# A change to a kernel

A Trainium2 kernel in raw Bass for eight cores. Each change is traced through the code before it is run; then its result is given, and at the end why.

## The inputs

From the reference program:

~~~python
D_MODEL = 1024
BATCH = 1
SEQ = 1024
DEPTH = 1
SSM_EXPAND = 2
SSM_D_INNER = SSM_EXPAND * D_MODEL
SSM_HEAD_DIM = 64
SSM_HEADS = SSM_D_INNER // SSM_HEAD_DIM
SSM_GROUPS = 8
SSM_STATE = 128
SSM_CONV = 4
SSM_CHUNK = 256
SSM_XBC = SSM_D_INNER + 2 * SSM_GROUPS * SSM_STATE
SC_WIDTH = D_MODEL
SC_CONV = 3
D_IN_PROJ = SSM_D_INNER + SSM_XBC + SSM_HEADS + 4 * SC_WIDTH
SPLIT_Z = SSM_D_INNER
SPLIT_XBC = SPLIT_Z + SSM_XBC
SPLIT_DT = SPLIT_XBC + SSM_HEADS
SPLIT_SCB = SPLIT_DT + SC_WIDTH
SPLIT_SCC = SPLIT_SCB + SC_WIDTH
SPLIT_SCX = SPLIT_SCC + SC_WIDTH
N_BRANCH = 2
DN_ALPHA = (2 * DEPTH) ** 0.25
DN_BETA = (8 * DEPTH) ** -0.25
LN_EPS = 1e-5
RMS_EPS = 1e-5
DT_MIN = 1e-3
DT_MAX = 1e-1
kernel_name = "hybrid_ssd_shortconv_gated_merge"
_drawn_inputs = setup_inputs
def setup_inputs(seed: int = 0) -> dict:
    key = jax.random.key(seed)
    ks = jax.random.split(key, 20)
    f32 = jnp.float32
    nrm = lambda k, shape, sc: jax.random.normal(k, shape, f32) * sc
    u_dt = jax.random.uniform(ks[7], (DEPTH, SSM_HEADS), f32)
    dt0 = jnp.exp(u_dt * (math.log(DT_MAX) - math.log(DT_MIN)) + math.log(DT_MIN))
    dt_bias = dt0 + jnp.log(-jnp.expm1(-dt0))
    return {
        "x": nrm(ks[0], (BATCH, SEQ, D_MODEL), 1.0),
        "c": nrm(ks[1], (BATCH, D_MODEL), 1.0),
        "w_mod": nrm(ks[2], (DEPTH, D_MODEL, 3 * D_MODEL), 0.5 * D_MODEL ** -0.5),
        "b_mod": nrm(ks[3], (DEPTH, 3 * D_MODEL), 0.01),
        "w_in": nrm(ks[4], (DEPTH, D_MODEL, D_IN_PROJ), D_MODEL ** -0.5),
        "conv_ssm_w": nrm(ks[5], (DEPTH, SSM_CONV, SSM_XBC), SSM_CONV ** -0.5),
        "conv_ssm_b": nrm(ks[6], (DEPTH, SSM_XBC), 0.01),
        "dt_bias": dt_bias,
        "a_log": jnp.log(jax.random.uniform(ks[8], (DEPTH, SSM_HEADS), f32, 1.0, 16.0)),
        "d_skip": 1.0 + nrm(ks[9], (DEPTH, SSM_HEADS), 0.1),
        "ssm_norm_w": 1.0 + nrm(ks[10], (DEPTH, SSM_D_INNER), 0.1),
        "conv_sc_w": nrm(ks[11], (DEPTH, SC_CONV, SC_WIDTH), SC_CONV ** -0.5),
        "w_branch_a": nrm(ks[12], (DEPTH, SSM_D_INNER, D_MODEL), DN_BETA * SSM_D_INNER ** -0.5),
        "w_branch_b": nrm(ks[13], (DEPTH, SC_WIDTH, D_MODEL), DN_BETA * SC_WIDTH ** -0.5),
        "w_gate": nrm(ks[14], (DEPTH, D_MODEL, N_BRANCH * D_MODEL), D_MODEL ** -0.5),
        "b_gate": nrm(ks[15], (DEPTH, N_BRANCH * D_MODEL), 0.01),
        "w_out": nrm(ks[16], (DEPTH, D_MODEL, D_MODEL), DN_BETA * D_MODEL ** -0.5),
        "ln_g": 1.0 + nrm(ks[17], (DEPTH, D_MODEL), 0.1),
        "ln_b": nrm(ks[18], (DEPTH, D_MODEL), 0.01),
    }
def setup_inputs(seed=0):
    import zlib
    import numpy as np
    out = dict(_drawn_inputs(seed))
    spreads = {}
    factors = {'b_mod': 8.0,
     'conv_ssm_b': 8.0,
     'd_skip': 8.0,
     'ssm_norm_w': 6.386,
     'b_gate': 30.065,
     'ln_b': 5.848}
    for name, (base, spread) in spreads.items():
        noise = np.random.default_rng([zlib.crc32(name.encode()), seed]).standard_normal(out[name].shape)
        drawn = base * np.exp(spread * noise) if base else spread * noise
        out[name] = __import__('jax').numpy.asarray(drawn.astype(out[name].dtype))
    for name, factor in factors.items():
        out[name] = (out[name] * factor).astype(out[name].dtype)
    return out
~~~

## The kernel

This version passes the check below. Parts that the changes do not touch are left out, as marked.

~~~python
import numpy as np
import concourse.bass as bass
from concourse import mybir
F32 = mybir.dt.float32
F32R = mybir.dt.float32r
ALU = mybir.AluOpType
ACT = mybir.ActivationFunctionType
N_CORES = 8
P = 128
SEQ = 1024
D = 1024
KT = D // P
CH = SEQ // P
OWN = SEQ - P
HALF = 512
INNER = 2 * D
GROUPS = 8
GW = INNER // GROUPS
HEADS = 32
HPG = HEADS // GROUPS
HD = INNER // HEADS
HALO = 4
WIN = P + HALO
LN_EPS = 1e-5
RMS_EPS = 1e-5
ALPHA = 2.0 ** 0.25
X_COL = INNER
B_COL = X_COL + INNER
C_COL = B_COL + GROUPS * P
DT_COL = C_COL + GROUPS * P
SCB_COL = DT_COL + HEADS
SCC_COL = SCB_COL + D
SCX_COL = SCC_COL + D
SCG_COL = SCX_COL + D
CONV_W = 0
CONV_B = CONV_W + 4 * 32
SC_W = CONV_B + 32
B_MOD = SC_W + 3 * 8
NORM_W = B_MOD + 16
C_VEC = NORM_W + 16
MASK = C_VEC + 8
N_PAR = MASK + CH
R_DTB, R_ALOG, R_DSKIP, R_GATE = 0, HEADS, 2 * HEADS, 3 * HEADS
R_MOD = R_GATE + 2 * D
R_LNG = R_MOD + D
R_LNB = R_LNG + D
R_C = R_LNB + D
N_ROWS = R_C + D
RAW, RING = 3, 5
TAIL_RAW = 4
AHEAD = RING - 1
CV = 2
X_BY_SCALAR = 6
MOD_RING = 2
WIN_RING = 3
LO_PARTS = 2
LO_COLS = HALF // LO_PARTS
def schedule():
# ... lines 59 to 65 left out
        21: ([("WA", 10), ("C", 7)], [("SCX", 7), ("WA", 11)]), 22: ([], [("GT", 1)]),
    }
    gate_mods = {5: (0,), 7: (1,), 8: (2,), 10: (3,), 11: (4,), 13: (5,), 14: (6,), 16: (7,), 17: (8,)}
    between = {16: [("qT", 0)], 19: [("gate", 0)], 22: [("qT", 1)]}
    jobs = [("first", 0), ("lo", ("P", 2, 0)), ("tap", 0), ("tap", 1),
            ("conv", 0), ("dt", 0), ("conv", 1), ("P", 2), ("dtT", 0), ("Q", 2), ("T", 0),
            ("tap", 2), ("C", 0), ("decay", 0), ("SCC", 0), ("hi", ("P", 3, 0)),
            ("conv", 2), ("Z", 0), ("T", 1), ("SCX", 0)]
    for i in range(3, 3 * GROUPS - 1):
        g, r = divmod(i, 3)
        jobs += [("P", i)] + (between.get(i, []) if r else [("A", g - 1)]) + [("Q", i), ("T", i - 1), ("tap", i)]
        jobs += own[i][0] + [("conv", i)] + own[i][1]
        jobs += [("mod", m) for m in gate_mods.get(i, ())] + [(("state", "y", "yT")[r], g - 1)]
        jobs += [("rms", g - 1)] if r == 2 else []
    i, g = 3 * GROUPS - 1, GROUPS - 1
    jobs += [("P", i), ("rms", g - 1), ("yT", g - 1), ("Q", i), ("tap", i), ("conv", i), ("hi", ("WA", 2 * g - 1, 0)),
             ("T", i - 1), ("WA", 2 * g - 2), ("GT", 0), ("T", i), ("A", g), ("WA", 2 * g - 1),
             ("state", g), ("WB", 0), ("y", g), ("WB", 1), ("yT", g), ("WB", 2), ("rms", g), ("WA", 2 * g), ("mix", 0),
             ("WB", 3), ("mT", 0), ("WA", 2 * g + 1), ("mix", 1), ("WO", 0), ("mT", 1), ("WO", 2), ("WO", 1), ("WO", 3)]
    return jobs
WINDOWS = ("C", "SCC", "SCX")
N_UNITS = {"first": 2, "P": 1, "Z": 4, "SG": 4, "SB": 4, "GT": 4,
           "WB": 2, "WA": 1, "WO": 2}
WHOLE = ("WB", "WO")
N_TFILLS = {"dt": 2, "dtT": 1, "decay": 1, "T": 2, "A": 1, "state": 1, "y": 1, "yT": 1, "qT": 1, "mT": 1, "gate": 2}
N_OFILLS = {"C": 1, "SCC": 1, "SCX": 1, "Z": 1, "SG": 1, "SB": 1, "GT": 1, "WB": 1, "WA": 1, "WO": 1}
def numbered():
    unit, tfill, ofill = {}, {}, {}
    n = t = o = 0
    for job in schedule():
        unit[job], tfill[job], ofill[job] = n, t, o
        n += N_UNITS.get(job[0], 0)
        t += N_TFILLS.get(job[0], 0)
        if job[0] in ("WB", "WO") and job[1] % 2:
            ofill[job] = ofill[(job[0], job[1] - 1)]
        else:
            o += N_OFILLS.get(job[0], 0)
    return unit, tfill, ofill, n
def tile_kind(i):
    return divmod(i, 3)
def conv_tile(i):
    g, r = tile_kind(i)
    return 16 + g if r == 0 else 2 * g + r - 1
def build(nc, x, par_in, rows_in, w_mod, w_mod_gate, w_dt, w_units, w_windows, out):
    jobs = schedule()
    unit, tfill, ofill, n_units = numbered()
    vector_units = [unit[(i[0], i[1])] + i[2] for kind, i in jobs if kind == "lo"]
    whole_units = [unit[job] + k for job in jobs if job[0] in WHOLE for k in range(N_UNITS[job[0]])]
    def lo_by_vector(n):
        return n in vector_units
    def slot_before(n):
        return max(m for m in range(n % RING, n, RING) if m not in whole_units)
    def split_count(n):
        return sum(m not in whole_units for m in range(n + 1))
    def lo_value(n):
        return sum(lo_by_vector(m) == lo_by_vector(n) and m not in whole_units for m in range(n + 1))
    top = [1152]
    def place(name, shape, dt=F32, at=None):
        size = (4 * int(np.prod(shape[1:])) + 31) // 32 * 32
        where = top[0] if at is None else at
        if at is None:
            top[0] += size
        return nc.alloc_sbuf_tensor_at(name, shape, dt, offset=where)
# ... lines 129 to 148 left out
    acc_g = place("acc_g", [P, D], at=xt_at + 24576)
# ... lines 150 to 187 left out
    dt_m = place("dt_m", [P, CH, HEADS])
    a_t = place("a_t", [P, CH, HEADS], at=small_at + 9 * 1024)
    a_hi = place("a_hi", [P, HEADS], F32R)
    a_lo = place("a_lo", [P, HEADS])
    wdec = place("wdec", [P, CH, HEADS])
    dec_in = place("dec_in", [P, HEADS])
    shift = place("shift", [P, KT])
    scale1 = place("scale1", [P, KT])
    stats = place("stats", [P, 2, 2, 6])
    mv = place("mv", [P, CH, 2])
    rstd = place("rstd", [P, CH])
    shift_x = place("shift_x", [P, CH], at=xw_at + 7424)
    sq = place("sq", [P, GROUPS])
    y_rstd = place("y_rstd", [P, GROUPS])
    eps = place("eps", [P, 2])
    stats_e, mv_e, rstd_e = stats[:, 0, :, :], mv[:, 0, :], rstd[:, 0:1]
    assert top[0] <= nc.sbuf_usable_end, (top[0], nc.sbuf_usable_end)
    raw_tail = place("raw_tail", [P, 2 * TAIL_RAW, 1024], at=u_at + 32 * 1024)
    mx = place("mx", [P, D], at=u_at)
    m_f = place("m_f", [P, KT, P], at=u_at + 4096)
    res = place("res", [P, D], at=u_at + 12288)
    ob = place("ob", [P, D], at=u_at + 16384)
    mb = place("mb", [P, D], at=u_at + 24576)
    x_own = place("x_own", [P, D], at=u_at + 8192)
    lng_b = place("lng_b", [P, D], at=u_at + 20480)
    lnb_b = place("lnb_b", [P, D], at=u_at + 28672)
    pair = [nc.alloc_psum_tensor(f"pair{k}", [P, SEQ], F32) for k in range(2)]
    tbs = nc.alloc_psum_tensor("tbs", [P, SEQ], F32)
    tb = [tbs[:, HALF * k:HALF * (k + 1)] for k in range(2)]
    ows = nc.alloc_psum_tensor("ows", [P, SEQ], F32)
    ow = [ows[:, HALF * k:HALF * (k + 1)] for k in range(2)]
    S = nc.alloc_semaphore
    consts = S("consts")
    par_in_s, heads_in, wdt_in = S("par_in"), S("heads_in"), S("wdt_in")
    x_in = [S(f"x_in{k}") for k in range(CH)]
    mod_in = [S(f"mod_in{k}") for k in range(MOD_RING)]
    raw_in = [S(f"raw_in{k}") for k in range(RAW + TAIL_RAW)]
    win_in, win_used = [S(f"win_in{k}") for k in range(WIN_RING)], S("windows_multiplied")
    uwin_s, uwin_ready = S("u_window_copied"), S("u_window_masked")
    hi_done, lo_pool, lo_vec = S("hi_done"), S("lo_by_pool"), S("lo_by_vector")
    wdt_hi_s, wdt_lo_s = S("wdt_hi_done"), S("wdt_lo_done")
    used = S("units_multiplied")
    t_filled, t_free = S("t_filled"), [S("t_free0"), S("t_free1")]
    o_free = [S("o_free0"), S("o_free1")]
    ln_s, var_s, root_s, rstd_s = S("ln_steps"), S("variance_and_eps"), S("inverse_root"), S("rstd_ready")
    xn_act, xn_vec, xn_pool = S("x_normed_act"), S("x_normed_vec"), S("x_normed_pool")
    sc_in, c_in, c_bank_s = [S(f"w_sc_in{k}") for k in range(KT)], S("c_row_in"), S("c_broadcast")
    mod_ready, gate_s, b1_s = S("mod_ready"), S("gate_steps"), S("scale_bias_plus_one")
    x_filled, uf_s, uhi_s, ulo_s, um_s = S("x_filled"), S("u_written"), S("u_hi"), S("u_lo"), S("u_masked")
    ulo_vec, um_vec = S("u_lo_by_vector"), S("u_masked_by_vector")
    tap_s, conv_s, silu_s = S("first_tap"), S("taps_added"), S("tile_ready")
    dt_sum_s, dts, dta, exp_a_s = S("dt_parts_added"), S("dt_steps"), S("dt_act_steps"), S("exp_a_ready")
    bo_s = S("b_own_copied")
    c_s, c_ready, v_s = S("c_taps"), S("c_ready"), S("v_steps")
    am_s = S("am_ready")
    st_s, m_s, comb_s, sq_s = S("state_copied"), S("m_ready"), S("combine_steps"), S("squared")
    ms_s, y_rstd_s = S("y_mean_square"), S("y_rstd_ready")
    yhi_s = S("y_hi_written")
    tg_s = S("tg_ready")
    bg_in, late_in = S("gate_block_bias_in"), S("late_in")
    mb_s, mx_s, fin_s = S("mix_prepared"), S("mixed"), S("final_steps")
    out_ready, out_s = S("out_weighted"), S("out_stored")
    GT_ORDER = [i for kind, i in jobs if kind == "GT"]
    win_jobs = [job for job in jobs if job[0] in WINDOWS]
    win_count = win_jobs.index
    tail = unit[("WA", 2 * GROUPS - 3)]
    def raw_slot(n):
        m = n - tail
        if m < 0:
            return n % RAW
        turn = m % (RAW + TAIL_RAW)
        return RAW + turn if turn < TAIL_RAW else (tail - RAW + turn - TAIL_RAW) % RAW
    def raw_loads(n):
        return sum(raw_slot(m) == raw_slot(n) for m in range(n + 1))
    def raw_unit(n):
        slot = raw_slot(n)
        if slot < RAW:
            return raw[:, slot, :].rearrange("p (j c) -> p j c", j=2)
        return raw_tail[:, 2 * (slot - RAW):2 * (slot - RAW) + 2, 0:HALF]
    def hi_unit(n):
        return w_hi[:, n % RING, :].rearrange("p (j c) -> p j c", j=2)
    def lo_unit(n):
        return w_lo[:, n % RING, :].rearrange("p (j c) -> p j c", j=2)
    def last_unit(job):
        return unit[job] + N_UNITS[job[0]] - 1
    def wait_used(eng, job):
        eng.wait_ge(used, last_unit(job) + 1)
    def wait_window(eng, job):
        eng.wait_ge(win_used, win_count(job) + 1)
    def wait_t(eng, t):
        eng.wait_ge(t_filled, t + 1)
    def wait_t_read(eng, t):
        eng.wait_ge(t_free[t % 2], t // 2 + 1)
    def wait_o_read(eng, o):
        eng.wait_ge(o_free[o % 2], o // 2 + 1)
    def wait_lo(eng, n):
        eng.wait_ge(lo_vec if lo_by_vector(n) else lo_pool, lo_value(n))
    def u_lo(tensor_tensor, eng, kt, t, done, masked):
        hs = slice(HALF * t, HALF * (t + 1))
        eng.wait_ge(uhi_s, kt + 1)
        parts = LO_PARTS if t == 0 else 1
        for part in range(parts):
            cs = slice(HALF * t + HALF // parts * part, HALF * t + HALF // parts * (part + 1))
            last = tensor_tensor(u2[:, 1, kt, cs], uf[:, kt % 2, cs], u2[:, 0, kt, cs], ALU.subtract)
        last.then_inc(done, 1)
        eng.wait_ge(done, kt + 1)
        ends = u2[:, :, kt, hs].rearrange("p a (c n) -> p a c n", c=4)[:, :, :, P - HALO:P]
        mask = par[:, MASK + 4 * t:MASK + 4 * t + 4].unsqueeze(2).unsqueeze(1).broadcast_to([P, 2, 4, HALO])
        tensor_tensor(ends, ends, mask, ALU.mult).then_inc(masked, 1)
    def bg_of(k):
        return bg_last if k == len(GT_ORDER) - 1 else bg_row
    def heads_of(row, g, n=HPG, h0=0):
        return row[:, HPG * g + h0:HPG * g + h0 + n]
    with nc.Block() as block:
        @block.sync
        def _(sp):
            def load_gate_mod(m):
                if m >= MOD_RING:
                    sp.wait_ge(gate_s, m - MOD_RING + 1)
                if m < KT:
                    sp.dma_start(wm[:, m % MOD_RING, :], w_mod_gate[m]).then_inc(mod_in[m % MOD_RING], 16)
                else:
                    sp.dma_start(wm[0:1, m % MOD_RING, :], rows_in[0:1, R_MOD:R_MOD + D]).then_inc(mod_in[m % MOD_RING], 16)
            def load_unit(n):
                if tail <= n < tail + TAIL_RAW:
                    wait_used(sp, ("P", 3 * GROUPS - 1))
                elif n >= RAW:
                    before = n - (RAW + TAIL_RAW if n >= tail else RAW)
                    if before in whole_units:
                        sp.wait_ge(used, before + 1)
                    else:
                        wait_lo(sp, before)
                sp.dma_start(raw_unit(n), w_units[n].rearrange("p (j c) -> p j c", j=2)).then_inc(raw_in[raw_slot(n)], 16)
            def load_x(first, end):
                for c in range(first, end):
                    sp.dma_start(xt[:, c, :], x[P * c:P * (c + 1), :]).then_inc(x_in[c], 16)
            def load_mod(kt):
                for a in range(2):
                    sp.dma_start(w_sc[:, a, kt, :], w_mod[kt, a]).then_inc(sc_in[kt], 16)
            sp.dma_start(par[:], par_in).then_inc(par_in_s, 16)
            sp.dma_start(c_row[:], rows_in[0:1, R_C:R_C + D]).then_inc(c_in, 16)
            load_x(0, CH)
            load_unit(0)
            load_mod(0)
            load_unit(1)
            for kt in range(1, KT):
                load_mod(kt)
            sp.dma_start(wdt_raw[:], w_dt).then_inc(wdt_in, 16)
            sp.dma_start(heads_row[:], rows_in[0:1, 0:R_GATE].partition_broadcast(P).rearrange("p a d -> p (a d)")
                         ).then_inc(heads_in, 16)
            def load_window(job):
                k = win_count(job)
                if k >= WIN_RING:
                    sp.wait_ge(win_used, k - WIN_RING + 1)
                sp.dma_start(w_win[:, k % WIN_RING, :], w_windows[k]).then_inc(win_in[k % WIN_RING], 16)
            gt_loaded = [0]
            def load_gate_bias():
                k = gt_loaded[0]
                gt_loaded[0] += 1
                if k == len(GT_ORDER) - 1:
                    sp.wait_ge(gate_s, KT + 1)
                elif k:
                    wait_o_read(sp, ofill[("GT", GT_ORDER[k - 1])])
                sp.dma_start(bg_of(k)[:],
                             rows_in[0:1, R_GATE + HALF * GT_ORDER[k]:R_GATE + HALF * (GT_ORDER[k] + 1)]
                             .partition_broadcast(P).rearrange("p a d -> p (a d)")).then_inc(bg_in, 16)
            mod_at = {}
            for m in range(KT + 1):
                slot = [i for kind, i in jobs[:jobs.index(("mod", m))] if kind == "P"][-1]
                mod_at.setdefault(unit[("P", slot)], []).append(m)
            gt_at = {unit[("GT", b)]: b for b in GT_ORDER}
            win_at = {}
            for k, job in enumerate(win_jobs):
                slot_free = unit[win_jobs[k - WIN_RING]] + RING if k >= WIN_RING else 0
                win_at.setdefault(max(unit[job], slot_free), []).append(job)
            for n in range(2, n_units):
                for m in mod_at.get(n, []):
                    load_gate_mod(m)
                if n in gt_at:
                    load_gate_bias()
                if n == unit[("WO", 0)]:
                    wait_o_read(sp, ofill[("GT", 0)])
                    sp.dma_start(x_own[:], x[OWN:SEQ, :]).then_inc(late_in, 16)
                    for dst, r0 in ((lng_b, R_LNG), (lnb_b, R_LNB)):
                        sp.dma_start(dst[:], rows_in[0:1, r0:r0 + D].partition_broadcast(P).rearrange("p a d -> p (a d)")
                                     ).then_inc(late_in, 16)
                for job in win_at.get(n, []):
                    load_window(job)
                load_unit(n)
            for b in range(2):
                h = slice(HALF * b, HALF * (b + 1))
                sp.wait_ge(fin_s, 8 + b)
                sp.dma_start(out[:, h], ob[:, h]).then_inc(out_s, 16)
            sp.wait_ge(out_s, 32)
        @block.scalar
        def _(act):
            a_ = nc.scalar
            split = [0]
            def split_hi(upto):
                while split[0] <= min(upto, n_units - 1):
                    n = split[0]
                    split[0] += 1
                    if n in whole_units:
                        continue
                    act.wait_ge(raw_in[raw_slot(n)], 16 * raw_loads(n))
                    if n >= RING:
                        act.wait_ge(used, slot_before(n) + 1)
                    a_.copy(hi_unit(n), raw_unit(n)).then_inc(hi_done, 1)
            def normalise(c):
                act.wait_ge(rstd_s, c // (CH // 2) + 1)
                a_.activation(xt[:, c, :], xt[:, c, :], ACT.Identity, bias=shift_x[:, c:c + 1],
                              scale=rstd[:, c:c + 1]).then_inc(xn_act, 1)
            def u_fill(kt):
                act.wait_ge(x_filled, kt + 1)
                act.wait_ge(mod_ready, 2 * kt + 2)
                if kt >= 2:
                    act.wait_ge(ulo_s, kt - 1)
                    act.wait_ge(ulo_vec, kt - 1)
                    act.wait_ge(uwin_s, kt - 1)
                a_.activation(uf[:, kt % 2, :], tbs[:], ACT.Identity, bias=shift[:, kt:kt + 1],
                              scale=scale1[:, kt:kt + 1]).then_inc(uf_s, 1)
                act.wait_ge(uf_s, kt + 1)
                a_.copy(u2[:, 0, kt, :], uf[:, kt % 2, :]).then_inc(uhi_s, 1)
                a_.copy(u_win[:, kt, :], uf[:, kt % 2, SEQ - WIN:SEQ]).then_inc(uwin_s, 1)
            for c in range(CH // 2):
                normalise(c)
# ... lines 414 to 424 left out
            for job in jobs:
# ... lines 426 to 438 left out
                elif kind == "tap":
                    ct = conv_tile(i)
                    wait_used(act, ("first", 0) if i < 2 else ("P", i))
                    if i == 0:
                        act.wait_ge(uwin_s, KT)
# ... lines 444 to 464 left out
                elif kind == "T" and tile_kind(i)[1] == 0:
# ... lines 466 to 516 left out
        def _(pool):
            g_ = nc.gpsimd
            g_.memset(mhalf[:], -0.5).then_inc(consts, 1)
            g_.memset(ones[:], 1.0).then_inc(consts, 1)
            pool.wait_ge(consts, 2)
            g_.affine_select(out=ident[:], in_=ones[:], compare_op=ALU.is_equal, fill=0.0, base=0,
                             pattern=[[-1, P]], channel_multiplier=1).then_inc(consts, 1)
            g_.affine_select(out=tri[:], in_=ones[:], compare_op=ALU.is_ge, fill=0.0, base=0,
                             pattern=[[1, P]], channel_multiplier=-1).then_inc(consts, 1)
            g_.affine_select(out=strict[:], in_=ones[:], compare_op=ALU.is_gt, fill=0.0, base=0,
                             pattern=[[-1, P]], channel_multiplier=1).then_inc(consts, 1)
            pool.wait_ge(consts, 5)
            g_.tensor_copy(strict_r[:], strict[:]).then_inc(consts, 1)
            def split_lo(n):
                pool.wait_ge(hi_done, split_count(n))
                for j in range(2):
                    for h in range(LO_PARTS):
                        cs = slice(LO_COLS * h, LO_COLS * (h + 1))
                        last = g_.tensor_tensor(lo_unit(n)[:, j, cs], raw_unit(n)[:, j, cs], hi_unit(n)[:, j, cs],
                                                ALU.subtract)
                last.then_inc(lo_pool, 1)
            roots = [0]
            def inverse_root(out, var, scale, eps, root, done):
                roots[0] += 1
                g_.tensor_scalar(ms[:, 0:root], var, scale, eps, ALU.mult, ALU.add).then_inc(var_s, 1)
                pool.wait_ge(var_s, roots[0])
                g_.tensor_tensor(out, ms[:, 0:root], mhalf[:, 0:root], ALU.pow).then_inc(done, 1)
            def x_rstd(half):
                cs = slice(CH // 2 * half, CH // 2 * (half + 1))
                pool.wait_ge(ln_s, 3 * CH // 2 * (half + 1))
                inverse_root(rstd[:, cs], mv[:, cs, 1], 1.0, LN_EPS, CH // 2, root_s)
            def y_root(g):
                pool.wait_ge(sq_s, g + 1)
                inverse_root(y_rstd[:, g:g + 1], sq[:, g:g + 1], 1.0 / GW, RMS_EPS, 1, y_rstd_s)
            pool.wait_ge(par_in_s, 16)
            x_rstd(0)
            x_rstd(1)
            pool.wait_ge(rstd_s, 2)
            g_.tensor_scalar(xt[:, CH - 1, :], xt[:, CH - 1, :], rstd[:, CH - 1:CH], shift_x[:, CH - 1:CH], ALU.mult, ALU.add
                             ).then_inc(xn_pool, 1)
            split_lo(0)
            for kt in range(KT):
                u_lo(g_.tensor_tensor, pool, kt, 0, ulo_s, um_s)
                if kt == 0:
                    split_lo(1)
                if kt == KT - 1:
                    pool.wait_ge(wdt_hi_s, 1)
                    g_.tensor_tensor(wdt[:, :, HEADS:2 * HEADS], wdt_raw[:], wdt[:, :, 0:HEADS], ALU.subtract
                                     ).then_inc(wdt_lo_s, 1)
            am_at = {unit[("P", min(3 * g + 3, 3 * GROUPS - 1))]: g for g in range(GROUPS)}
            root_at = {unit[("WA", 2 * g)]: g for g in range(GROUPS - 2)}
            root_at[unit[("WA", 2 * GROUPS - 4)]] = GROUPS - 2
            root_at[unit[("WA", 2 * GROUPS - 1)]] = GROUPS - 1
            for n in range(2, n_units):
                if not lo_by_vector(n) and n not in whole_units:
                    split_lo(n)
                if n in root_at:
                    y_root(root_at[n])
                if n in am_at:
                    g = am_at[n]
                    pool.wait_ge(dts, 13)
                    wait_t(pool, tfill[("decay", 0)])
                    if g:
                        wait_t(pool, tfill[("A", g - 1)])
                    for am, a_own in ((am_hi, a_hi), (am_lo, a_lo)):
                        g_.tensor_tensor(am[:], tri[:].unsqueeze(1).broadcast_to([P, HPG, P]),
                                         heads_of(a_own, g).unsqueeze(2).broadcast_to([P, HPG, P]), ALU.mult
                                         ).then_inc(am_s, 1)
            pool.wait_ge(fin_s, 7)
            inverse_root(rstd_e, mv_e[:, 1:2], 1.0, LN_EPS, 1, root_s)
        @block.vector
        def _(dve):
            v = nc.vector
            dve.wait_ge(par_in_s, 16)
            def x_rstd(half):
                cs = slice(CH // 2 * half, CH // 2 * (half + 1))
                dve.wait_ge(root_s, half + 1)
                v.scalar_tensor_tensor(out=shift_x[:, cs], in0=mv[:, cs, 0], scalar=-1.0, in1=rstd[:, cs],
                                       op0=ALU.mult, op1=ALU.mult).then_inc(rstd_s, 1)
            def x_stats(c):
                dve.wait_ge(x_in[c], 16)
                if c >= 2:
                    dve.wait_ge(ln_s, 3 * (c - 1))
                for k in range(2):
                    v.bn_stats(stats[:, c % 2, k, :], xt[:, c, HALF * k:HALF * (k + 1)]).then_inc(ln_s, 1)
                dve.wait_ge(ln_s, 3 * c + 2)
                v.bn_aggr(mv[:, c, :], stats[:, c % 2, :, :].rearrange("p a b -> p (a b)")).then_inc(ln_s, 1)
            def add_mod(kt):
                dve.wait_ge(sc_in[kt], 32)
                if kt == 0:
                    dve.wait_ge(c_bank_s, 1)
                    dve.wait_ge(b1_s, 1)
                for a, start, total in ((0, par[:, B_MOD + kt:B_MOD + kt + 1], shift), (1, b_scale1[:, kt:kt + 1], scale1)):
                    v.tensor_tensor_reduce(out=w_sc[:, a, kt, :], in0=w_sc[:, a, kt, :], in1=ows[:], scale=1.0, scalar=start,
                                           op0=ALU.mult, op1=ALU.add, accum_out=total[:, kt:kt + 1]).then_inc(mod_ready, 1)
            def add_gate_mod(m):
                dve.wait_ge(mod_in[m % MOD_RING], 16 * (m // MOD_RING + 1))
                rows = wm[:, m % MOD_RING, :]
                if m:
                    dve.wait_ge(gate_s, m)
                if m == 0:
                    v.tensor_scalar(acc_g[:], rows, par[:, C_VEC:C_VEC + 1], None, ALU.mult).then_inc(gate_s, 1)
                elif m < KT:
                    v.scalar_tensor_tensor(out=acc_g[:], in0=rows, scalar=par[:, C_VEC + m:C_VEC + m + 1], in1=acc_g[:],
                                           op0=ALU.mult, op1=ALU.add).then_inc(gate_s, 1)
                else:
                    v.tensor_tensor(acc_g[0:1, :], acc_g[0:1, :], rows[0:1, :], ALU.add).then_inc(gate_s, 1)
            def split_lo(n):
                dve.wait_ge(hi_done, split_count(n))
                v.tensor_tensor(lo_unit(n), raw_unit(n), hi_unit(n), ALU.subtract).then_inc(lo_vec, 1)
            v.tensor_scalar(b_scale1[:], par[:, B_MOD + KT:B_MOD + 2 * KT], 1.0, None, ALU.add).then_inc(b1_s, 1)
            for c in range(CH // 2 + 1):
                x_stats(c)
# ... lines 630 to 647 left out
                def done(ins):
                    step[0] += 1
                    ins.then_inc(dts, 1)
# ... lines 651 to 687 left out
            for job in jobs:
# ... lines 689 to 710 left out
                elif kind == "T" and tile_kind(i)[1]:
# ... lines 712 to 780 left out
                elif kind == "y":
# ... lines 782 to 793 left out
                    dve.wait_ge(comb_s, 4 * i + 2)
                    v.tensor_tensor(yt[:], yt[:], bank[:, GW:2 * GW], ALU.add).then_inc(t_free[t % 2], 1)
                    wait_t_read(dve, t)
                    wait_o_read(dve, ofill[("Z", i // 2)])
# ... lines 798 to 806 left out
                elif kind == "WA":
# ... lines 808 to 813 left out
                    if g:
                        wait_o_read(dve, ofill[("WA", i - 2)])
                        ins = v.scalar_tensor_tensor(out=ya[:, h], in0=ow[o % 2][:], scalar=y_rstd[:, g:g + 1],
                                                     in1=ya[:, h], op0=ALU.mult, op1=ALU.add)
# ... lines 818 to 820 left out
                elif kind == "mix":
                    job = ("WA", 2 * GROUPS - 2 + i)
                    o, h = ofill[job], slice(HALF * i, HALF * (i + 1))
                    wait_used(dve, job)
                    dve.wait_ge(y_rstd_s, GROUPS)
                    v.scalar_tensor_tensor(out=mx[:, h], in0=ow[o % 2][:], scalar=y_rstd[:, GROUPS - 1:GROUPS],
                                           in1=tg[:, h], op0=ALU.mult, op1=ALU.mult).then_inc(o_free[o % 2], 1)
                    wait_o_read(dve, o)
                    dve.wait_ge(mb_s, 4 * i + 4)
                    v.tensor_tensor(mx[:, h], mx[:, h], mb[:, h], ALU.add).then_inc(mx_s, 1)
                elif kind == "WB":
                    b = i // 2
                    h = slice(HALF * b, HALF * (b + 1))
                    if i % 2 == 0:
                        dve.wait_ge(tg_s, 4)
                        v.tensor_scalar(tg[:, h], tg[:, h], 1.0, None, ALU.add).then_inc(mb_s, 1)
                        wait_o_read(dve, ofill[("WA", 2 * GROUPS - 4 + b)])
                        dve.wait_ge(mb_s, 4 * b + 1)
                        v.tensor_tensor(ya[:, h], ya[:, h], tg[:, h], ALU.mult).then_inc(mb_s, 1)
                    else:
                        wait_used(dve, job)
                        v.scalar_tensor_tensor(out=mb[:, h], in0=tg[:, D + HALF * b:D + HALF * (b + 1)], scalar=1.0,
                                               in1=ow[o % 2][:], op0=ALU.add, op1=ALU.mult).then_inc(o_free[o % 2], 1)
                        wait_o_read(dve, o)
                        dve.wait_ge(mb_s, 4 * b + 2)
                        v.tensor_tensor(mb[:, h], mb[:, h], ya[:, h], ALU.add).then_inc(mb_s, 2)
                elif kind == "qT":
                    wait_t(dve, t)
                    wait_o_read(dve, ofill[("SCX", 4 * i + 3)])
                    v.tensor_tensor(h_f[:, 4 * i:4 * i + 4, :].rearrange("p c n -> p (c n)"), tb[t % 2][:],
                                    v_sc[:, 4 * i:4 * i + 4, :].rearrange("p c n -> p (c n)"), ALU.mult
                                    ).then_inc(t_free[t % 2], 1)
                elif kind == "WO" and i % 2:
                    b = i // 2
                    h = slice(HALF * b, HALF * (b + 1))
                    wait_used(dve, job)
                    dve.wait_ge(late_in, 48)
                    wait_t_read(dve, tfill[("gate", 0)] + b)
                    v.scalar_tensor_tensor(out=res[:, h], in0=ow[o % 2][:], scalar=0.5, in1=acc_g[:, h],
                                           op0=ALU.mult, op1=ALU.mult).then_inc(fin_s, 1)
                    dve.wait_ge(fin_s, 3 * b + 1)
                    v.scalar_tensor_tensor(out=res[:, h], in0=x_own[:, h], scalar=ALPHA, in1=res[:, h], op0=ALU.mult,
                                           op1=ALU.add).then_inc(fin_s, 1)
                    dve.wait_ge(fin_s, 3 * b + 2)
                    v.bn_stats(stats_e[:, b, :], res[:, h]).then_inc(fin_s, 1)
            dve.wait_ge(fin_s, 6)
            v.bn_aggr(mv_e, stats_e.rearrange("p a b -> p (a b)")).then_inc(fin_s, 1)
            dve.wait_ge(fin_s, 7)
            for b in range(2):
                h = slice(HALF * b, HALF * (b + 1))
                v.scalar_tensor_tensor(out=res[:, h], in0=res[:, h], scalar=mv_e[:, 0:1], in1=lng_b[:, h],
                                       op0=ALU.subtract, op1=ALU.mult).then_inc(out_ready, 1)
            for b in range(2):
                h = slice(HALF * b, HALF * (b + 1))
                dve.wait_ge(out_ready, b + 1)
                dve.wait_ge(root_s, 3)
                v.scalar_tensor_tensor(out=ob[:, h], in0=res[:, h], scalar=rstd_e[:, 0:1], in1=lnb_b[:, h],
                                       op0=ALU.mult, op1=ALU.add).then_inc(fin_s, 1)
        @block.tensor
        def _(pe):
            mm = nc.tensor.matmul
            tr = nc.tensor.transpose
            def three(bank, s_hi, s_lo, m_hi, m_lo, start, stop):
                mm(bank, s_hi, m_hi, start=start, stop=False)
                mm(bank, s_hi, m_lo, start=False, stop=False)
                return mm(bank, s_lo, m_hi, start=False, stop=stop)
            def tile_part(n, i, h, ks):
                s, hs = n % RING, slice(HALF * h, HALF * (h + 1))
                for k in ks:
                    f = slice(P * k, P * (k + 1))
                    last = three(pair[i % 2][:, hs], w_hi[:, s, f], w_lo[:, s, f], u2[:, 0, k, hs], u2[:, 1, k, hs],
                                 k == 0, k == KT - 1)
                return last
            def unit_block(bank, n, j, hi, lo):
                wait_lo(pe, n)
                for k in (2 * j, 2 * j + 1):
                    s, cs = n % RING, slice(HALF * (k % 2), HALF * (k % 2 + 1))
                    last = three(bank[:], hi[:, k, :], lo[:, k, :], w_hi[:, s, cs], w_lo[:, s, cs], k == 0, k == KT - 1)
                last.then_inc(used, 1)
            def whole_block(bank, n, j, rows):
                pe.wait_ge(raw_in[raw_slot(n)], 16 * raw_loads(n))
                for k in (2 * j, 2 * j + 1):
                    last = mm(bank[:], rows[:, k, :], raw_unit(n)[:, k % 2, :], start=k == 0, stop=k == KT - 1)
                last.then_inc(used, 1)
            def t_bank(t):
                if t >= 2:
                    wait_t_read(pe, t - 2)
                return tb[t % 2]
            def o_bank(o):
                if o >= 2:
                    wait_o_read(pe, o - 2)
                return ow[o % 2]
            def x_transposes(kt):
                if kt:
                    pe.wait_ge(uf_s, kt)
                for c in range(CH):
                    if kt == 0 and c % 4 == 0:
                        pe.wait_ge(xn_act, X_BY_SCALAR if c else CH // 2)
                    if kt == 0 and c == X_BY_SCALAR:
                        pe.wait_ge(xn_vec, CH - 1 - X_BY_SCALAR)
                        pe.wait_ge(xn_pool, 1)
                    last = tr(tbs[:, P * c:P * (c + 1)], xt[:, c, P * kt:P * (kt + 1)], ident[:])
                last.then_inc(x_filled, 1)
            def first_tile(n, k):
                wait_lo(pe, n)
                for h in range(2):
                    pe.wait_ge(um_vec if h else um_s, k + 1)
                    last = tile_part(n, n, h, (k,))
                if k == KT - 1:
                    last.then_inc(used, 1)
# ... lines 931 to 941 left out
            for job in jobs:
# ... lines 943 to 956 left out
                elif kind == "Q":
                    tile_part(unit[("P", i)], i, 1, range(KT)).then_inc(used, 1)
                elif kind == "dtT":
                    bank = t_bank(t)
                    for k in range(2):
                        wait_t_read(pe, tfill[("dt", 0)] + k)
                    for c in range(CH):
                        last = tr(bank[:, 2 * HEADS * c:2 * HEADS * (c + 1)], dt_raw[:, P * c:P * (c + 1)],
                                  ident[0:2 * HEADS, 0:2 * HEADS])
                    last.then_inc(t_filled, 1)
                elif kind == "decay":
# ... lines 968 to 970 left out
                    for d in range(1, CH - 1):
                        mm(bank[:, 0:HEADS * (CH - 1 - d)], ones[:], a_t[:, d:CH - 1, :], start=False, stop=d == CH - 2)
                    mm(bank[:, 256:256 + HEADS], tri[:], a_t[:, CH - 1, :], start=True, stop=True).then_inc(t_filled, 1)
                elif kind == "T":
                    pe.wait_ge(silu_s, i + 1)
# ... lines 976 to 979 left out
                                      cv[:, i % CV, HALF * h + P * c:HALF * h + P * (c + 1)], ident[:])
                        last.then_inc(t_filled, 1)
                elif kind in WINDOWS:
                    bank, w = o_bank(o), win_count(job)
                    pe.wait_ge(win_in[w % WIN_RING], 16 * (w // WIN_RING + 1))
                    if w == 0:
                        pe.wait_ge(uwin_ready, 1)
                    for k in range(KT):
                        last = mm(bank[:, 0:WIN], w_win[:, w % WIN_RING, P * k:P * (k + 1)], u_win[:, k, :],
                                  start=k == 0, stop=k == KT - 1)
                    last.then_inc(win_used, 1)
                elif kind in ("Z", "SG", "SB", "GT"):
                    bank = o_bank(o)
                    for j in range(4):
                        unit_block(bank, n + j, j, u2[:, 0, :, OWN:SEQ], u2[:, 1, :, OWN:SEQ])
                elif kind in ("WB", "WO"):
                    bank = ow[o % 2] if i % 2 else o_bank(o)
                    for j in range(2):
                        if kind == "WB":
                            wait_t_read(pe, tfill[("qT", i % 2)])
                        else:
                            wait_t_read(pe, tfill[("mT", i % 2)])
                        whole_block(bank, n + j, 2 * (i % 2) + j, h_f if kind == "WB" else m_f)
                elif kind == "A":
                    bank = t_bank(t)
                    pe.wait_ge(am_s, 2 * i + 2)
                    mm(bank[:], strict_r[:], am_hi[:].rearrange("p h l -> p (h l)"), start=True, stop=False)
                    mm(bank[:], strict_r[:], am_lo[:].rearrange("p h l -> p (h l)"), start=False, stop=True
                       ).then_inc(t_filled, 1)
                elif kind == "state":
                    bank = t_bank(t)
                    for r in range(3):
                        for k in range(2):
                            wait_t_read(pe, tfill[("T", 3 * i + r)] + k)
                    pe.wait_ge(bo_s, i + 1)
                    pe.wait_ge(c_ready, i + 1)
                    for c in range(CH - 1):
                        mm(bank[:, 0:GW], bt[:, c, :], xw[:, c, :], start=c == 0, stop=c == CH - 2)
                    mm(bank[:, GW:GW + P], b_own[:], c_own[:, i % 2, :], start=True, stop=True).then_inc(t_filled, 1)
                elif kind == "y":
                    bank = t_bank(t)
# ... lines 1021 to 1033 left out
                elif kind == "WA":
                    g = i // 2
                    bank, s = o_bank(o), n % RING
                    wait_t_read(pe, tfill[("yT", g)])
                    wait_lo(pe, n)
                    for j in range(2):
# ... lines 1040 to 1061 left out
    def stationary(w):
        return [w.reshape(KT, P, P).transpose(1, 0, 2).reshape(P, KT * P)]
    def moving(w):
        return [w[2 * P * j:2 * P * (j + 1)].reshape(2, P, HALF).transpose(1, 0, 2).reshape(P, 2 * HALF)
                for j in range(w.shape[0] // (2 * P))]
    def prefix(i):
        g, r = tile_kind(i)
        c0 = B_COL + P * g if r == 0 else X_COL + GW * g + P * (r - 1)
        return stationary(w_in[:, c0:c0 + P])
    units, windows = [], []
    for kind, i in schedule():
# ... lines 1073 to 1076 left out
        elif kind in WINDOWS:
            c0 = {"C": C_COL, "SCC": SCC_COL, "SCX": SCX_COL}[kind] + P * i
            windows += stationary(w_in[:, c0:c0 + P])
        elif kind in ("Z", "SG", "SB"):
# ... lines 1081 to 1092 left out
def kernel(**inputs):
# ... lines 1094 to 1097 left out
    columns = lambda row: row.reshape(-1, P).T
# ... lines 1099 to 1112 left out
    for core in range(N_CORES):
# ... lines 1114 to 1121 left out
    given = {name: nc.dram_tensor(name, value.shape, F32, kind="ExternalInput").ap() for name, value in in_maps[0].items()}
    out = nc.dram_tensor("out", (P, D), F32, kind="ExternalOutput").ap()
# ... lines 1124 to 1128 left out
~~~

## The check

Each version is built for the chip and then run in the instruction-level simulator with its race detector on. The run must end, and the outputs must be finite and agree with the reference within bounds. A version can fail by a data race, a semaphore race, a deadlock, NaN or inf, wrong values, a read of memory that it has not written, or a refusal by the build. The simulator fills memory that was never written with NaN and refuses most reads of bytes that still belong to an earlier tile.

## Change 1, to the kernel above

~~~diff
--- before.py
+++ after.py
@@ -13,6 +13,7 @@
 CH = SEQ // P
 OWN = SEQ - P
 HALF = 512
+QUARTER = 256
 INNER = 2 * D
 GROUPS = 8
 GW = INNER // GROUPS
@@ -78,9 +79,9 @@
         jobs += [("mod", m) for m in gate_mods.get(i, ())] + [(("state", "y", "yT")[r], g - 1)]
         jobs += [("rms", g - 1)] if r == 2 else []
     i, g = 3 * GROUPS - 1, GROUPS - 1
-    jobs += [("P", i), ("rms", g - 1), ("yT", g - 1), ("Q", i), ("tap", i), ("conv", i), ("hi", ("WA", 2 * g - 1, 0)),
-             ("T", i - 1), ("WA", 2 * g - 2), ("GT", 0), ("T", i), ("A", g), ("WA", 2 * g - 1),
-             ("state", g), ("WB", 0), ("y", g), ("WB", 1), ("yT", g), ("WB", 2), ("rms", g), ("WA", 2 * g), ("mix", 0),
+    jobs += [("rms", g - 1), ("P", i), ("yT", g - 1), ("Q", i), ("tap", i), ("hi", ("WA", 2 * g - 1, 0)), ("conv", i),
+             ("T", i - 1), ("WA", 2 * g - 2), ("GT", 0), ("T", i), ("WA", 2 * g - 1), ("A", g),
+             ("state", g), ("WB", 0), ("y", g), ("WB", 1), ("yT", g), ("rms", g), ("WB", 2), ("WA", 2 * g), ("mix", 0),
              ("WB", 3), ("mT", 0), ("WA", 2 * g + 1), ("mix", 1), ("WO", 0), ("mT", 1), ("WO", 2), ("WO", 1), ("WO", 3)]
     return jobs
 WINDOWS = ("C", "SCC", "SCX")
@@ -200,7 +201,7 @@
     sq = place("sq", [P, GROUPS])
     y_rstd = place("y_rstd", [P, GROUPS])
     eps = place("eps", [P, 2])
-    stats_e, mv_e, rstd_e = stats[:, 0, :, :], mv[:, 0, :], rstd[:, 0:1]
+    stats_e, mv_e, rstd_e = stats[:].rearrange("p a b c -> p (a b) c"), mv[:, 0, :], rstd[:, 0:1]
     assert top[0] <= nc.sbuf_usable_end, (top[0], nc.sbuf_usable_end)
     raw_tail = place("raw_tail", [P, 2 * TAIL_RAW, 1024], at=u_at + 32 * 1024)
     mx = place("mx", [P, D], at=u_at)
@@ -216,6 +217,7 @@
     tb = [tbs[:, HALF * k:HALF * (k + 1)] for k in range(2)]
     ows = nc.alloc_psum_tensor("ows", [P, SEQ], F32)
     ow = [ows[:, HALF * k:HALF * (k + 1)] for k in range(2)]
+    last_columns = tb[tfill[("mT", 0)] % 2][:, 0:QUARTER]
     S = nc.alloc_semaphore
     consts = S("consts")
     par_in_s, heads_in, wdt_in = S("par_in"), S("heads_in"), S("wdt_in")
@@ -244,7 +246,7 @@
     ms_s, y_rstd_s = S("y_mean_square"), S("y_rstd_ready")
     yhi_s = S("y_hi_written")
     tg_s = S("tg_ready")
-    bg_in, late_in = S("gate_block_bias_in"), S("late_in")
+    bg_in, x_own_in, late_in, last_s = S("gate_block_bias_in"), S("x_own_in"), S("late_in"), S("last_columns")
     mb_s, mx_s, fin_s = S("mix_prepared"), S("mixed"), S("final_steps")
     out_ready, out_s = S("out_weighted"), S("out_stored")
     GT_ORDER = [i for kind, i in jobs if kind == "GT"]
@@ -365,18 +367,18 @@
                     load_gate_mod(m)
                 if n in gt_at:
                     load_gate_bias()
-                if n == unit[("WO", 0)]:
+                if n == unit[("WO", 1)]:
                     wait_o_read(sp, ofill[("GT", 0)])
-                    sp.dma_start(x_own[:], x[OWN:SEQ, :]).then_inc(late_in, 16)
-                    for dst, r0 in ((lng_b, R_LNG), (lnb_b, R_LNB)):
-                        sp.dma_start(dst[:], rows_in[0:1, r0:r0 + D].partition_broadcast(P).rearrange("p a d -> p (a d)")
-                                     ).then_inc(late_in, 16)
+                    sp.dma_start(x_own[:], x[OWN:SEQ, :]).then_inc(x_own_in, 16)
                 for job in win_at.get(n, []):
                     load_window(job)
                 load_unit(n)
+            for dst, r0 in ((lng_b, R_LNG), (lnb_b, R_LNB)):
+                sp.dma_start(dst[:], rows_in[0:1, r0:r0 + D].partition_broadcast(P).rearrange("p a d -> p (a d)")
+                             ).then_inc(late_in, 16)
             for b in range(2):
                 h = slice(HALF * b, HALF * (b + 1))
-                sp.wait_ge(fin_s, 8 + b)
+                sp.wait_ge(fin_s, 12 + b)
                 sp.dma_start(out[:, h], ob[:, h]).then_inc(out_s, 16)
             sp.wait_ge(out_s, 32)
         @block.scalar
@@ -565,8 +567,8 @@
                                      ).then_inc(wdt_lo_s, 1)
             am_at = {unit[("P", min(3 * g + 3, 3 * GROUPS - 1))]: g for g in range(GROUPS)}
             root_at = {unit[("WA", 2 * g)]: g for g in range(GROUPS - 2)}
-            root_at[unit[("WA", 2 * GROUPS - 4)]] = GROUPS - 2
-            root_at[unit[("WA", 2 * GROUPS - 1)]] = GROUPS - 1
+            root_at[last_unit(("GT", 0))] = GROUPS - 2
+            root_at[last_unit(("WB", 3))] = GROUPS - 1
             for n in range(2, n_units):
                 if not lo_by_vector(n) and n not in whole_units:
                     split_lo(n)
@@ -582,7 +584,7 @@
                         g_.tensor_tensor(am[:], tri[:].unsqueeze(1).broadcast_to([P, HPG, P]),
                                          heads_of(a_own, g).unsqueeze(2).broadcast_to([P, HPG, P]), ALU.mult
                                          ).then_inc(am_s, 1)
-            pool.wait_ge(fin_s, 7)
+            pool.wait_ge(fin_s, 11)
             inverse_root(rstd_e, mv_e[:, 1:2], 1.0, LN_EPS, 1, root_s)
         @block.vector
         def _(dve):
@@ -852,20 +854,23 @@
                                     ).then_inc(t_free[t % 2], 1)
                 elif kind == "WO" and i % 2:
                     b = i // 2
-                    h = slice(HALF * b, HALF * (b + 1))
-                    wait_used(dve, job)
-                    dve.wait_ge(late_in, 48)
+                    dve.wait_ge(x_own_in, 16)
                     wait_t_read(dve, tfill[("gate", 0)] + b)
-                    v.scalar_tensor_tensor(out=res[:, h], in0=ow[o % 2][:], scalar=0.5, in1=acc_g[:, h],
-                                           op0=ALU.mult, op1=ALU.mult).then_inc(fin_s, 1)
-                    dve.wait_ge(fin_s, 3 * b + 1)
-                    v.scalar_tensor_tensor(out=res[:, h], in0=x_own[:, h], scalar=ALPHA, in1=res[:, h], op0=ALU.mult,
-                                           op1=ALU.add).then_inc(fin_s, 1)
-                    dve.wait_ge(fin_s, 3 * b + 2)
-                    v.bn_stats(stats_e[:, b, :], res[:, h]).then_inc(fin_s, 1)
-            dve.wait_ge(fin_s, 6)
+                    for first, groups, before in ([(0, 2, 0)] if b == 0 else [(2, 1, 4), (3, 1, 7)]):
+                        h = slice(QUARTER * first, QUARTER * (first + groups))
+                        dve.wait_ge(last_s, max(first, 1))
+                        v.scalar_tensor_tensor(out=res[:, h], in0=last_columns if first == 3 else ows[:, h], scalar=0.5, in1=acc_g[:, h],
+                                               op0=ALU.mult, op1=ALU.mult).then_inc(fin_s, 1)
+                        dve.wait_ge(fin_s, before + 1)
+                        v.scalar_tensor_tensor(out=res[:, h], in0=x_own[:, h], scalar=ALPHA, in1=res[:, h], op0=ALU.mult,
+                                               op1=ALU.add).then_inc(fin_s, 1)
+                        dve.wait_ge(fin_s, before + 2)
+                        for k in range(first, first + groups):
+                            v.bn_stats(stats_e[:, k, :], res[:, QUARTER * k:QUARTER * (k + 1)]).then_inc(fin_s, 1)
+            dve.wait_ge(fin_s, 10)
             v.bn_aggr(mv_e, stats_e.rearrange("p a b -> p (a b)")).then_inc(fin_s, 1)
-            dve.wait_ge(fin_s, 7)
+            dve.wait_ge(fin_s, 11)
+            dve.wait_ge(late_in, 32)
             for b in range(2):
                 h = slice(HALF * b, HALF * (b + 1))
                 v.scalar_tensor_tensor(out=res[:, h], in0=res[:, h], scalar=mv_e[:, 0:1], in1=lng_b[:, h],
@@ -992,6 +997,25 @@
                     bank = o_bank(o)
                     for j in range(4):
                         unit_block(bank, n + j, j, u2[:, 0, :, OWN:SEQ], u2[:, 1, :, OWN:SEQ])
+                elif kind == "WO" and i:
+                    bank = ow[o % 2] if i % 2 else o_bank(o)
+                    wait_t_read(pe, tfill[("mT", i % 2)])
+                    for j in range(2):
+                        pe.wait_ge(raw_in[raw_slot(n + j)], 16 * raw_loads(n + j))
+                    def columns(cs, n0, ks, dst=None):
+                        for k in ks:
+                            last = mm(bank[:, cs] if dst is None else dst, m_f[:, k, :], raw_unit(n0 + (k % 4) // 2)[:, k % 2, cs], start=k == 0,
+                                      stop=k == KT - 1)
+                        return last
+                    low, high, half = slice(0, QUARTER), slice(QUARTER, HALF), KT // 2
+                    if i == 1:
+                        columns(slice(0, HALF), n, range(half, KT)).then_inc(last_s, 1)
+                    elif i == 2:
+                        columns(low, n, range(half))
+                    else:
+                        columns(low, n, range(half, KT)).then_inc(last_s, 1)
+                        columns(high, unit[("WO", 2)], range(half), last_columns)
+                        columns(high, n, range(half, KT), last_columns).then_inc(last_s, 1)
                 elif kind in ("WB", "WO"):
                     bank = ow[o % 2] if i % 2 else o_bank(o)
                     for j in range(2):
~~~

### Trace

1. Hunks in diff order.
 - `QUARTER = 256`.
 - The schedule tail swaps `rms`/`P`, `hi`/`conv`, `A g`/`WA 2g-1` and `WB 2`/`rms g`.
 - `stats_e` becomes [P,4,6] over both `stats` slots.
 - `last_columns` names 256 columns of the `mT 0` bank.
 - New semaphores are `x_own_in` and `last_s`.
 - SP: the `x_own` load moves to `WO 1`; `lng_b`/`lnb_b` load after all units; the output wait is `12 + b`.
 - Pool: `root_at` keys move; the last wait is `fin_s` 11.
 - DVE: the `WO` finish uses pieces of 512, 256 and 256 columns.
 - PE: a new branch handles `WO` 1, 2 and 3.

2. Numbering. Do the swaps move a fill or unit? `rms`, `hi` and `conv` own none. `A` has only a tfill and `WA` only an ofill and a unit. `unit`, `tfill` and `ofill` are therefore unchanged. With u = unit of `WA 12`: P23 = u-1, GT0 = u+1..u+4, WA13 = u+5 = `tail`, WB0 = u+6,7, WB1 = u+8,9, WB2 = u+10,11, WA14 = u+12, WB3 = u+13,14, WA15 = u+15, WO0 = u+16,17, WO2 = u+18,19, WO1 = u+20,21, WO3 = u+22,23.

3. DVE now reads `ows[:, h]`, not `ow[o % 2]`. Is WO0 in bank 0? Ofills before WO0: C 8, SCC 8, SCX 8, Z 4, SG 2, SB 2, GT 4, WA 16, and WB 2 because odd WB jobs share. The sum is 54, so WO0/WO1 use `ow[0]` and WO2/WO3 use ofill 55, `ow[1]`. Part of `schedule` is left out; the SG and SB counts come from 1024 columns in blocks of 512, and equal counts keep the sum even. Slice 0:512 is `ow[0]` and 512:768 is `ow[1]` low.

4. PE accumulation. WO0 falls to the old branch since `elif kind == "WO" and i` is false: k=0..3, start at k=0. WO2: `columns(low, n, range(half))` starts `ow[1]` low with k=0..3. WO1 adds k=4..7 to `ow[0]`, last_s=1. WO3 adds k=4..7 to `ow[1]` low, last_s=2, then k=0..3 from WO2's units with start in `last_columns`, then k=4..7, last_s=3. Each bank sees one start and no competing group, so the bank-wide clearing of written bits described in the Trainium skill's "PSUM — Partial Sum Buffer" harms nothing. `n0 + (k % 4) // 2` gives n0,n0,n0+1,n0+1, the same as `whole_block`. Columns 256:512 of `ow[1]` are never filled and never read.

5. Are WO2's weights still in `raw` and `raw_tail` when WO3 reads them late? The tail ring has 7 slots; reuse of u+18 would be u+25, beyond the last unit u+23. The last load u+23 replaces u+16, with `sp.wait_ge(used, before + 1)` = u+17, and WO0 still increments `used`. Loads up to u+22 replace units up to u+15. No printed wait asks for the increments that WO1..3 drop. All four jobs wait `raw_in` for their own units before use.

6. Is `last_columns` free? `mT 0` and `mT 1` are successive fills, so different banks. WO2 executes `wait_t_read(pe, tfill[("mT", 0)])` before WO3 writes there, and no later t fill exists. The ordering survives a slow `mT 1` reader, because that one is in the other bank.

7. Bank collisions. DVE reads `ow[0]` after last_s 1 while PE may write `ow[1]` and the tb bank. After last_s 2 it reads `ow[1]` while PE writes tb. After 3 it reads tb with PE finished. Matmuls finish in program order per the Trainium skill's "TensorE: Matmul & The Clock Gate", so the increment on the last matmul covers WO0's partial sum also. Each DVE instruction has only one PSUM tensor input; shapes are [P,512] or [P,256] on both sides.

8. `fin_s`: b=0 gives 1, 2, then stats 3 and 4. Piece 2 with before=4 gives 5, 6, 7. Piece 3 with before=7 gives 8, 9, 10. Aggregate waits 10 and makes 11; `ob` makes 12 and 13. Pool waits 11 and SP waits 12, 13. `last_s` waits are 1, 2, 3 against three increments. All match.

9. `stats` slot 1 is newly overwritten; its last reader is `bn_aggr` of c=7. Does DVE know it has ended? Pool's `x_rstd(1)` waits `ln_s` 3*4*2=24, covering every aggregate, then increments `root_s`; DVE waits `root_s` 2 in its own `x_rstd(1)`, whose `rstd_s` 2 the rest needs. The call is in omitted lines, but `rstd_s` must reach 2. Four equal counts of 256 flatten to 24 values, matching the aggregate's layout.

10. Late loads. `x_own` at u+8192..12288, `lng_b` at 20480, `lnb_b` at 28672: the first load waits for GT0's read, and the others follow on SP after that wait. `mx`, `m_f`, `res`, `ob`, `mb` and `raw_tail` do not overlap them. DVE waits `x_own_in` 16, its only DMA, and `late_in` 32, the total of two DMAs, before reading `lng_b` and later `lnb_b`. The removed 48 is split without loss.

11. `hi` before `conv`: ACT splits through u+5, and that split waits `used` >= slot_before(u+5)+1 = u+1, meaning WA12 is multiplied. Does WA12 need ACT's conv 23? PE order is yT6, Q23, T22, WA12. T22 wants `silu_s` 23, from conv 22. T22's second fill wants the yT6 read, placed before `hi`. WA12 wants `wait_lo(u)`, the yT6 read and the WA11 read. ACT splits u..u+4 before it stops. T23, which needs conv 23, comes after WA12. The cycle does not close, and DVE's conv 23 has its first tap from the earlier `tap`. The omitted conv lines cannot be inspected further.

12. `y_root(6)` after GT0's last unit: DVE's WA12 waits for it, presumably by `y_rstd_s` 7 in omitted lines. Pool first needs u+4 split: hi needs used >= u (P23), and the raw load needs lo of u+1. Neither needs DVE's WA12. `rms 6` precedes it. WA13 on PE wants WA12's bank read, reached afterwards.

13. `y_root(7)` at u+14: between are whole units and WA14. WA14's hi waits used >= u+3 (slot u+7 is whole, u+2 is GT0). `mix 0` needs WA14 multiplied anyway, so no new need arises before `y_rstd_s` 8. The earlier `rms 7` can only release it sooner; its body is omitted. The final `ms` use comes behind `fin_s` 11, after `mix` has consumed root 7.

14. `A 7` after WA13: PE needs DVE to read WA12, then issues A7. DVE runs T23 before WA13 and neither waits for A7. Pool prepares `am` at P23's unit, earlier. The swap leaves the A fill number alone. `rms 6` before P23 depends on y6, which precedes P23 on PE and whose preceding units are no later than GT1.

15. Weighing: no fault found. The riskiest new access is the reuse of the `mT 0` bank as `last_columns`, closed by WO2's `wait_t_read(pe, tfill[("mT", 0)])`. The next is the hard-wired `ows[:, h]`, closed by parity 54. Residual doubt is in the omitted conv and rms bodies. A pass is expected.

Verdict before the run: it passes the check (chance of passing: 87 in 100).

### Result

The version passed the check. It also gave the right result on a Trainium2 chip.

## Why change 1 passed

A near version failed with a data race:

~~~text
PsumBankConflict: PSUM bank conflict (core 0): DVE READ(ows) and the earlier PE WRITE(ows) both use PSUM bank 7, partitions 0-31, and nothing orders them: the earlier instruction is PE instruction #2228 and engine DVE is only synchronized with PE instructions through #2220.
Prior Instruction I-5338 :  PE Matmult out=[dt.float32@ows_set+768:[[1024, 128], [1, 256]]] in=[dt.float32@raw_51_set+1792:[[3072, 128], [1, 256]], dt.float32@m_f_126_set+896:[[1024, 128], [1, 128]]] start_tensor_calc=False stop_tensor_calc=True tile_size=(128, 128) tile_position=(0, 0)  update:S[last_columns]++1
[cut]
~~~

From that version to this one:

~~~diff
--- before.py
+++ after.py
@@ -218,4 +218,5 @@
     ows = nc.alloc_psum_tensor("ows", [P, SEQ], F32)
     ow = [ows[:, HALF * k:HALF * (k + 1)] for k in range(2)]
+    last_columns = tb[tfill[("mT", 0)] % 2][:, 0:QUARTER]
     S = nc.alloc_semaphore
     consts = S("consts")
@@ -859,5 +860,5 @@
                         h = slice(QUARTER * first, QUARTER * (first + groups))
                         dve.wait_ge(last_s, max(first, 1))
-                        v.scalar_tensor_tensor(out=res[:, h], in0=ows[:, h], scalar=0.5, in1=acc_g[:, h],
+                        v.scalar_tensor_tensor(out=res[:, h], in0=last_columns if first == 3 else ows[:, h], scalar=0.5, in1=acc_g[:, h],
                                                op0=ALU.mult, op1=ALU.mult).then_inc(fin_s, 1)
                         dve.wait_ge(fin_s, before + 1)
@@ -1002,7 +1003,7 @@
                     for j in range(2):
                         pe.wait_ge(raw_in[raw_slot(n + j)], 16 * raw_loads(n + j))
-                    def columns(cs, n0, ks):
+                    def columns(cs, n0, ks, dst=None):
                         for k in ks:
-                            last = mm(bank[:, cs], m_f[:, k, :], raw_unit(n0 + (k % 4) // 2)[:, k % 2, cs], start=k == 0,
+                            last = mm(bank[:, cs] if dst is None else dst, m_f[:, k, :], raw_unit(n0 + (k % 4) // 2)[:, k % 2, cs], start=k == 0,
                                       stop=k == KT - 1)
                         return last
@@ -1014,6 +1015,6 @@
                     else:
                         columns(low, n, range(half, KT)).then_inc(last_s, 1)
-                        columns(high, unit[("WO", 2)], range(half))
-                        columns(high, n, range(half, KT)).then_inc(last_s, 1)
+                        columns(high, unit[("WO", 2)], range(half), last_columns)
+                        columns(high, n, range(half, KT), last_columns).then_inc(last_s, 1)
                 elif kind in ("WB", "WO"):
                     bank = ow[o % 2] if i % 2 else o_bank(o)
~~~

The easiest place to break was the overlap in the last block. DVE finishes columns 512:768 of `ows` after `last_s` 2 while PE still computes the final 256 columns.

In the near version those columns went to the upper half of the same `ow[1]`. The message shows it: PE #2228 writes `ows_set+768`, the last matmul with `last_columns`++1. DVE is ordered only through #2220, and the eight matmuls of the upper columns (k = 0..3, then 4..7) are #2221 to #2228. The DVE instruction is not named. It is likely the piece `(2, 1, 4)`, whose `last_s` wait is 2. Its columns are disjoint from the write, yet the PSUM page of the Trainium skill forbids two engines in one bank × quadrant at once, and the message applies that rule to bank 7.

Here `last_columns = tb[tfill[("mT", 0)] % 2][:, 0:QUARTER]` moves both halves of that sum into another bank. DVE reads it when `first == 3`, behind `last_s` 3. The bank is free because WO2 already waits `wait_t_read(pe, tfill[("mT", i % 2)])` with i = 2, and mT 1 uses the other `tb` bank. WO3's weights from WO2 stay in `raw` and `raw_tail`: seven slots would reuse u+18 only at u+25, past the last unit u+23.

The near version was not run on a chip.

The trace in hindsight. The forecast was right. Steps 6 and 7 decided it: step 7 gave DVE `ow[0]`, `ow[1]` and the tb bank after `last_s` 1, 2 and 3, with PE in other banks after the first two and finished after the third. The near message confirms step 3's parity of 54, since WO3's upper columns lie at 768 in `ows`.

Step 13 is false in "between are whole units and WA14": WA13, at u+5, also lies between the two new root positions u+4 and u+14. Its hi split needs used >= u+1, as step 11 found, so the conclusion stands.

Steps 9, 11, 12 and 13 rested partly on left-out lines. The simulator pass settles for the checker that the `hi`/`conv` and `rms` moves do not deadlock.

To carry over. When a PSUM result is split so that one engine reads early columns while TensorE still fills later ones, check that the two parts lie in different banks, not just in disjoint columns. Then check that the borrowed bank's last reader was waited for.
